# A change to a kernel

A Trainium2 kernel in raw Bass. Each change is traced through the code before it is run; then its result is given, and at the end why.

## The inputs

From the reference program:

~~~python
D_MODEL = 1024
BATCH = 1
SEQ = 2048
DEPTH = 1
D_MIX = D_MODEL
ATTN_WIDTH = D_MIX // 2
SSM_WIDTH = D_MIX - ATTN_WIDTH
QK_NOPE_DIM = 128
QK_ROPE_DIM = 64
V_HEAD_DIM = 128
N_ATTN_HEADS = ATTN_WIDTH // V_HEAD_DIM
Q_RANK = D_MODEL // 4
KV_RANK = D_MODEL // 8
ROPE_THETA = 10000.0
Q_BLOCK = 128
SSM_GROUP_CH = 16
SSM_GROUPS = SSM_WIDTH // SSM_GROUP_CH
SSM_STATE = 64
DT_MIN = 1e-3
DT_MAX = 1e-1
EPS = 1e-6
SPLITS = (Q_RANK, KV_RANK, QK_ROPE_DIM, ATTN_WIDTH, SSM_WIDTH, SSM_WIDTH)
D_IN = sum(SPLITS)
CTX_LEN = 256
GRID_W = 64
HEAD_DIM = 64
ATTN_HEADS = 8
ATTN_KV_HEADS = 2
GQA_GROUP = ATTN_HEADS // ATTN_KV_HEADS
RET_HEADS = 4
RET_QK_DIM = 64
RET_V_DIM = 128
ATTN_WIDTH_2 = ATTN_HEADS * HEAD_DIM
RET_WIDTH = RET_HEADS * RET_V_DIM
MIX_WIDTH = ATTN_WIDTH_2 + RET_WIDTH
PROJ_SIZES = (ATTN_WIDTH_2, ATTN_KV_HEADS * HEAD_DIM, ATTN_KV_HEADS * HEAD_DIM,
              RET_HEADS * RET_QK_DIM, RET_HEADS * RET_QK_DIM, RET_WIDTH, RET_WIDTH)
N_GROUPS = 4
def setup_inputs(seed=0):
    out = dict(first_inputs(seed))
    for name, value in second_inputs(seed + 1).items():
        if name != "x":
            out[name + "_2"] = value
    return out
def setup_inputs(seed=0):
    import zlib
    import numpy as np
    out = dict(_drawn_inputs(seed))
    spreads = {}
    factors = {'s5_lam_re': 64.0,
     'b_glu': 8.0,
     'ctx_2': 4.735,
     'c_ctx_2': 4.066,
     'b_ada_2': 6.044,
     'norm1_g_2': 5.173,
     'attn_q_norm_2': 8.0,
     'attn_k_norm_2': 8.0,
     'ret_gn_g_2': 8.0,
     'ret_gn_b_2': 8.0,
     'norm2_g_2': 4.031,
     'moe_b_grp_2': 8.0,
     'moe_b_exp_2': 27.973}
    for name, (base, spread) in spreads.items():
        noise = np.random.default_rng([zlib.crc32(name.encode()), seed]).standard_normal(out[name].shape)
        drawn = base * np.exp(spread * noise) if base else spread * noise
        out[name] = jnp.asarray(drawn.astype(out[name].dtype))
    for name, factor in factors.items():
        out[name] = (out[name] * factor).astype(out[name].dtype)
    return out
~~~

## The kernel

This version passes the check below. Parts that the changes do not touch are left out, as marked.

~~~python
import math
from contextlib import ExitStack
import numpy as np
import concourse.bass as bass
from concourse import mybir
F32 = mybir.dt.float32
I32 = mybir.dt.int32
F32R = mybir.dt.float32r
ALU = mybir.AluOpType
ACT = mybir.ActivationFunctionType
AX_X = mybir.AxisListType.X
ds = bass.ds
# ... lines 13 to 16 left out
SEQ = 2048
# ... lines 18 to 45 left out
def tiles(eng, n, body, last=1, up=None):
# ... lines 47 to 113 left out
def project_u(nc, I, D, C, E):
# ... lines 115 to 122 left out
    with ExitStack() as ctx:
# ... lines 124 to 154 left out
        S = {n: k.sem(n) for n in names}
        w_loaded = [k.sem(f"w_loaded{n}") for n in range(PIECES)]
        x_loaded, h_stored, gs_stored = ([k.sem(f"{n}{b}") for b in range(2)] for n in ("x_loaded", "h_stored", "gs_stored"))
# ... lines 158 to 162 left out
        def _(sp):
            w_view = I["w_in"].rearrange("(k p) n -> p k n", p=P)
            def load_x(t):
                if t >= 2:
                    sp.wait_ge(S["hT_ps"], 2 * (t - 1))
                sp.dma_start(X[t % 2][:], I["x"][t * P:(t + 1) * P, :]).then_inc(x_loaded[t % 2], 16)
# ... lines 169 to 276 left out
        def _(act):
            def square_sum(t):
                b = t % 2
                act.wait_ge(x_loaded[b], 16 * (t // 2 + 1))
# ... lines 281 to 554 left out
        S = {n: k.sem(n) for n in names}
# ... lines 556 to 959 left out
        S = {n: k.sem(n) for n in names}
# ... lines 961 to 1317 left out
def s5(nc, I, D, C, M):
    TURNS = NG // HG
    HD2 = 2 * HG
    with ExitStack() as ctx:
        k = Kit(nc, ctx, "s5", C["spent"])
        d_col = k.sb("d_col", [P, NG])
        RING = 3
# ... lines 1325 to 1337 left out
        S = {n: k.sem(n) for n in names}
        x_loaded, t_loaded = ([k.sem(f"{n}{b}") for b in range(RING)] for n in ("x_loaded", "t_loaded"))
# ... lines 1340 to 1375 left out
        def load_inputs(eng, h, times):
            b = h % RING
            for t in times:
                eng.dma_start(X[b][t * GC:(t + 1) * GC, :, :], u_view[t, :, h * HG:(h + 1) * HG, :]).then_inc(x_loaded[b], 16)
# ... lines 1380 to 1431 left out
        def _(pe):
# ... lines 1433 to 1452 left out
            def states(h, j):
                b, r, n = h % 2, h % RING, HD2 * h + j
                if j == 0:
                    pe.wait_ge(S["w_moved"], USES * h + 4)
                    pe.wait_ge(x_loaded[r], 16 * T8 * (h // RING + 1))
# ... lines 1458 to 1561 left out
def mix_1(nc, I, D, C, M):
    with ExitStack() as ctx:
# ... lines 1564 to 1588 left out
        S = {n: k.sem(n) for n in names}
        loaded, x_loaded, stored, y_loaded = ([k.sem(f"{n}{b}") for b in range(2)] for n in ("loaded", "x_loaded", "stored", "y_loaded"))
# ... lines 1591 to 1603 left out
        def _(sp):
# ... lines 1605 to 1612 left out
            def load_x(t):
                sp.dma_start(XT[t.b][:], I["x"][t.tokens(), :]).then_inc(x_loaded[t.b], 16)
# ... lines 1615 to 1651 left out
        def _(dve):
# ... lines 1653 to 1664 left out
            def add_x(t):
                dve.wait_ge(S["tmp_ready"], t.i + 1)
                dve.wait_ge(x_loaded[t.b], 16 * t.n + 16)
# ... lines 1668 to 1859 left out
def project_2(nc, I, D, C, M):
    with ExitStack() as ctx:
# ... lines 1862 to 1885 left out
        S = {n: k.sem(n) for n in names}
        x_loaded = [M["x_first_loaded"], k.sem("x_loaded1")]
# ... lines 1888 to 1922 left out
        def _(sp):
# ... lines 1924 to 1926 left out
            def load_x(i, b, ctx_tile=False):
                src = I["ctx"][(i - NT) * P:(i - NT + 1) * P, :] if ctx_tile else D["x1"][ds(i * P, P), :]
                sp.dma_start(X[b][:], src).then_inc(x_loaded[b], 16)
# ... lines 1930 to 2017 left out
        def _(act):
            def square_sum(t):
                i, b = t.i, t.b
                act.wait_ge(x_loaded[b], 16 * t.n + 16)
# ... lines 2022 to 2172 left out
def attention_2(nc, I, C, D, M):
# ... lines 2174 to 2179 left out
    RING, LAG = 6, 4
# ... lines 2181 to 2184 left out
    with ExitStack() as ctx:
# ... lines 2186 to 2195 left out
        PH, PL = (k.sb(n, [P, RING, QW], F32R) for n in ("PH", "PL"))
# ... lines 2197 to 2206 left out
        S = {n: k.sem(n) for n in names}
# ... lines 2208 to 2212 left out
        def _(sp):
# ... lines 2214 to 2227 left out
            for n in range(SURE, NB + 1):
# ... lines 2229 to 2237 left out
            sp.wait_ge(S["yb_zeroed"], 16 * (NB + 1 - SURE))
# ... lines 2239 to 2449 left out
        S = {n: k.sem(n) for n in names}
# ... lines 2451 to 2678 left out
NE = NGRP * EPG
DE = 512
NL = NGRP + NE
NB = 2 * SEQ // P + NE - 1
NBT = NB + 3
# ... lines 2684 to 2687 left out
def mix_2(nc, I, D, C, M):
    with ExitStack() as ctx:
# ... lines 2690 to 2709 left out
        S = {n: k.sem(n) for n in names}
        loaded, a_loaded, x_loaded, stored = ([k.sem(f"{n}{b}") for b in range(2)] for n in ("loaded", "a_loaded", "x_loaded", "stored"))
# ... lines 2712 to 2721 left out
        def _(sp):
# ... lines 2723 to 2731 left out
            def load_x(t):
                sp.dma_start(X1[t.b][:], D["x1"][t.tokens(), :]).then_inc(x_loaded[t.b], 16)
# ... lines 2734 to 2863 left out
        def _(dve):
# ... lines 2865 to 2879 left out
            def tile(t):
# ... lines 2881 to 2889 left out
                dve.wait_ge(x_loaded[b], 16 * t.n + 16)
# ... lines 2891 to 2911 left out
def dispatch(nc, I, D, C, M):
    with ExitStack() as ctx:
# ... lines 2914 to 2926 left out
        cnt, nblk, last, start = (k.sb(n, [P, NE]) for n in "cnt nblk last start".split())
# ... lines 2928 to 2932 left out
        in_block = k.sb("in_block", [P, 2 * NT, NB + 1], F32R)
# ... lines 2934 to 2937 left out
        S = {n: k.sem(n) for n in names}
# ... lines 2939 to 2966 left out
        def _(pe):
# ... lines 2968 to 2975 left out
            for q in range(4):
                pe.wait_ge(S["rows_in"], q + 1)
                for j in range(8 * q, 8 * q + 8):
                    mm = pe.matmul(ps[:, 0:NB + 1], in_row[:, j, :], in_block[:, j, :], start=j == 0, stop=j == 2 * NT - 1)
            mm.then_inc(S["listed"], 1)
        @block.vector
        def _(dve):
# ... lines 2983 to 3049 left out
            shape = [P, 2 * NT, NB + 1]
            tt(in_block[:], bcast(flat(of_block).unsqueeze(2), shape), bcast(blocks_c[:, 0:NB + 1].unsqueeze(1), shape), ALU.is_equal)
            for n in range(2):
                d = dve.tensor_tensor(in_block[:, n * NT:(n + 1) * NT, :], in_block[:, n * NT:(n + 1) * NT, :],
                                      bcast(token[:].unsqueeze(2), [P, NT, NB + 1]), ALU.mult)
            d.then_inc(S["tokens_in"], 1)
            for q in range(4):
                js = slice(8 * q, 8 * q + 8)
                dve.tensor_tensor(in_row[:, js, :], bcast(flat(of_row)[:, js].unsqueeze(2), [P, 8, P]), bcast(rows[:].unsqueeze(1), [P, 8, P]),
                                  ALU.is_equal).then_inc(S["rows_in"], 1)
            do(dve.tensor_copy(M["dest"][:], dest[:]))
            tt(M["block_new2"][0:1, 2:NBT], blk[0:1, 2:NBT], blk[0:1, 0:NBT - 2], ALU.is_gt)
            tt(M["block_new"][0:1, 1:NBT], blk[0:1, 1:NBT], blk[0:1, 0:NBT - 1], ALU.is_gt)
            do(dve.tensor_scalar(pairs[:], last[:, NE - 1:NE], 0.5, 0.25 - 1.0, ALU.mult, ALU.add))
            do(dve.tensor_scalar(pairs[:], pairs[:], ROUND, None, ALU.add))
            do(dve.tensor_scalar(pairs[:], pairs[:], ROUND, None, ALU.subtract))
            do(dve.tensor_copy(M["pairs_in_use"][:], pairs[:]))
            do(dve.memset(M["slots"][:, NB + 1:NBT], SEQ))
            dve.wait_ge(S["listed"], 1)
            dve.tensor_scalar(M["slots"][:, 0:NB + 1], ps[:, 0:NB + 1], float(SEQ), None, ALU.add).then_inc(S["slots_ready"], 1)
def load_residual(sp, D, M, n):
    rows = D["x2"].rearrange("(n p) d -> p n d", p=P)
    sp.dma_start(M["X2"][n][:].rearrange("p (n d) -> p n d", d=DM), rows[:, 4 * n:4 * n + 4, :]).then_inc(M["x2_loaded"][n], 16)
def experts(nc, I, D, C, M):
    with ExitStack() as ctx:
        k = Kit(nc, ctx, "e", C["spent"])
        KD = DE // P
        kinds = ("gate", "up", "down")
        W = M["W"]
        WH = {n: k.sb(f"{n}_high", [P, KC * DE], F32R) for n in kinds}
        WL = {n: k.sb(f"{n}_low", [P, KC * DE], F32R) for n in kinds}
        XG = M["XG"]
        XH, XL = ([k.sb(f"{n}{b}", [P, KC, P], F32R) for b in range(2)] for n in ("XH", "XL"))
        TH, HH = k.sb("TH", [P, DE]), k.sb("HH", [P, KD, P])
        HTH, HTL = (k.sb(n, [P, KD, P], F32R) for n in ("HTH", "HTL"))
        Y = [k.sb(f"Y{b}", [P, DM]) for b in range(2)]
        pT = k.ps("pT", (P, 2, BANK))
        pG, pU, pH = k.ps("pG"), k.ps("pU"), k.ps("pH")
        pD = k.ps("pD", (P, 2, BANK))
        names = "turn t_ps xt_high xt_low g_ps u_ps th_ready silu_ready hh_ready ht_ps ht_high ht_low d_ps y_ready".split()
        S = {n: k.sem(n) for n in names}
        w_high, w_low = ({n: k.sem(f"{what}_{n}") for n in kinds} for what in ("w_high", "w_low"))
        w_loaded = {n: [k.sem(f"w_loaded_{n}{b}") for b in range(len(W[n]))] for n in kinds}
        x_loaded, stored = M["rows_gathered"], [k.sem(f"stored{b}") for b in range(2)]
        block = ctx.enter_context(nc.Block())
        in_use = ((SURE - 1) // 2, NB // 2, M["pairs_in_use"][0:1, 0:1])
        view = {"gate": I["moe_w_gate"].rearrange("e (p k) n -> p e (k n)", p=P),
                "up": I["moe_w_up"].rearrange("e (p k) n -> p e (k n)", p=P),
                "down": I["moe_w_down"].rearrange("e (p k) n -> p e (k n)", p=P)}
        def after(t):
            return Tile(t.i + 1, 1 - t.b, t.n + t.b)
        def raw(n, t):
            return W[n][t.b if n == "up" else 0]
        def raw_loaded(n, t):
            return (w_loaded["up"][t.b], 16 * t.n + 16) if n == "up" else (w_loaded[n][0], 16 * t.i + 16)
        @block.sync
        def _(sp):
            wait = waiting_sp(sp, S["turn"])
            for b in range(2):
                sp.sem_inc(stored[b], 16)
            def load(n, t, free=None):
                e = sp.value_load(M["block_expert"][0:1, ds(t.i, 1)], min_val=0, max_val=NE - 1)
                changed = M["block_new2" if n == "up" else "block_new"]
                new = None if isinstance(t.i, int) and t.i < len(W[n]) else sp.value_load(changed[0:1, ds(t.i, 1)], min_val=0, max_val=1)
                if free is not None:
                    wait(w_low[n], free)
                sp.dma_start(raw(n, t)[:].unsqueeze(1), view[n][:, ds(e, 1), :], cond=new).then_inc(raw_loaded(n, t)[0], 16)
            def store(t):
                wait(S["y_ready"], t.i + 2)
                sp.dma_start(D["yb"][ds(t.i * P, P), :], Y[t.b][:]).then_inc(stored[t.b], 16)
            for n in ("gate", "up"):
                sp.wait_ge(M["first_loaded"][n], 16)
                sp.sem_inc(w_loaded[n][0], 16)
            load("gate", tile_at(1), 1)
            def tile(t):
                i = t.i
                load("down", t, None if t.first else i)
                load("up", after(t), None if t.first else i)
                if not t.first:
                    store(t.before())
                load("gate", Tile(i + 2, t.b, t.n + 1), i + 2)
            pairs = tiles_in_use(sp, *in_use, tile)
            last = last_in_use(pairs)
            wait(w_loaded["gate"][0], 16 * last.i + 48)
            wait(w_low["gate"], last.i + 2)
            load_residual(sp, D, M, 0)
            wait(w_loaded["up"][0], 16 * pairs + 32)
            wait(w_loaded["up"][1], 16 * pairs + 16)
            wait(w_low["up"], last.i + 1)
            load_residual(sp, D, M, 1)
# ... lines 3140 to 3145 stand in the diff
        def _(pool):
            k.clear_spent(pool)
            for i in range(2, NB + 2):
                pool.wait_ge(S["t_ps"], i - 1)
                pool.wait_ge(x_loaded[i % 2], 16 * (i // 2))
                gather(pool, D, M, i)
            pool.wait_ge(x_loaded[0], 16 * (NB // 2 + 2))
            pool.wait_ge(x_loaded[1], 16 * (NB // 2 + 1))
        @block.tensor
        def _(pe):
            def transposed(t):
                pe.wait_ge(x_loaded[t.b], 16 * t.n + 16)
                for c in range(KC):
                    tr = pe.transpose(pT[:, c // 4, (c % 4) * P:(c % 4 + 1) * P], XG[t.b][:, c * P:(c + 1) * P], C["ident"][:])
                tr.then_inc(S["t_ps"], 1)
            def gate_up(t, bank, n, x, w, first=False, last=False):
                for c in range(KC):
                    mm = pe.matmul(bank[:], x[t.b][:, c, :], w[n][:, c * DE:(c + 1) * DE], start=first and c == 0, stop=last and c == KC - 1)
                return mm
            def hidden_transposed(t):
                pe.wait_ge(S["hh_ready"], t.i + 1)
                for c in range(KD):
                    tr = pe.transpose(pH[:, c * P:(c + 1) * P], HH[:, c, :], C["ident"][:])
                tr.then_inc(S["ht_ps"], 1)
            def down(t):
                i = t.i
                pe.wait_ge(S["ht_high"], i + 1)
                pe.wait_ge(w_high["down"], i + 1)
                pe.wait_ge(S["y_ready"], i + 1)
                def product(x, w, first=False, last=False):
                    for h in range(2):
                        for c in range(KD):
                            cols = slice(c * DM + h * BANK, c * DM + (h + 1) * BANK)
                            mm = pe.matmul(pD[:, h, :], x[:, c, :], w["down"][:, cols], start=first and c == 0, stop=last and c == KD - 1)
                    return mm
                product(HTH, WH, first=True)
                pe.wait_ge(w_low["down"], i + 1)
                product(HTH, WL)
                pe.wait_ge(S["ht_low"], i + 1)
                product(HTL, WH, last=True).then_inc(S["d_ps"], 1)
            def tile(t):
                i = t.i
                pe.wait_ge(S["xt_high"], i + 1)
                pe.wait_ge(w_high["gate"], i + 1)
                if not t.first:
                    pe.wait_ge(S["silu_ready"], i)
                gate_up(t, pG, "gate", XH, WH, first=True)
                if not t.first:
                    hidden_transposed(t.before())
                pe.wait_ge(S["xt_low"], i + 1)
                gate_up(t, pG, "gate", XL, WH)
                pe.wait_ge(w_low["gate"], i + 1)
                gate_up(t, pG, "gate", XH, WL, last=True).then_inc(S["g_ps"], 1)
                transposed(after(t))
                if not t.first:
                    down(t.before())
                pe.wait_ge(w_high["up"], i + 1)
                gate_up(t, pU, "up", XH, WH, first=True)
                gate_up(t, pU, "up", XL, WH)
                pe.wait_ge(w_low["up"], i + 1)
                gate_up(t, pU, "up", XH, WL, last=True).then_inc(S["u_ps"], 1)
            def skipped(j):
                pe.wait_ge(S["t_ps"], 2 * j + 3)
                pe.sem_inc(S["t_ps"], 2)
            pe.sem_inc(S["d_ps"], 1)
            transposed(tile_at(0))
            last = last_in_use(tiles_in_use(pe, *in_use, tile, skipped))
            hidden_transposed(last)
            down(last)
        @block.scalar
        def _(act):
            def high(n, t):
                act.wait_ge(*raw_loaded(n, t))
                act.activation(WH[n][:], raw(n, t)[:], ACT.Copy).then_inc(w_high[n], 1)
            def move(t):
                act.wait_ge(S["t_ps"], t.i + 1)
                act.activation(XH[t.b][:].rearrange("p a b -> p (a b)"), pT[:].rearrange("p a b -> p (a b)"), ACT.Copy).then_inc(S["xt_high"], 1)
            def move_hidden(t):
                act.wait_ge(S["ht_ps"], t.i + 1)
                act.wait_ge(S["d_ps"], t.i + 1)
                act.activation(HTH[:].rearrange("p a b -> p (a b)"), pH[:], ACT.Copy).then_inc(S["ht_high"], 1)
            def results(t):
                act.wait_ge(stored[t.b], 16 * t.n + 16)
                act.wait_ge(S["d_ps"], t.i + 2)
                act.activation(Y[t.b][:], pD[:].rearrange("p a b -> p (a b)"), ACT.Copy).then_inc(S["y_ready"], 1)
            def tile(t):
                i = t.i
                if not t.first:
                    act.wait_ge(S["u_ps"], i)
                high("up", t)
                if not t.first:
                    move_hidden(t.before())
                act.wait_ge(S["g_ps"], i + 1)
                if not t.first:
                    act.wait_ge(S["silu_ready"], i)
                act.activation(TH[:], pG[:], ACT.Tanh, scale=0.5).then_inc(S["th_ready"], 1)
                high("gate", after(t))
                move(after(t))
                if not t.first:
                    results(t.before())
                high("down", t)
            act.sem_inc(S["y_ready"], 1)
            high("gate", tile_at(0))
            move(tile_at(0))
            last = last_in_use(tiles_in_use(act, *in_use, tile))
            move_hidden(last)
            results(last)
            act.wait_ge(S["y_ready"], last.i + 2)
            act.dma_start(D["yb"][ds(last.i * P, P), :], Y[last.b][:]).then_inc(stored[last.b], 16)
        @block.vector
        def _(dve):
            by_chunk = lambda x: x[:].rearrange("p (q c) -> p c q", c=KD)
            def low(n, t):
                dve.wait_ge(w_high[n], t.i + 1)
                dve.tensor_tensor(WL[n][:], raw(n, t)[:], WH[n][:].bitcast(F32), ALU.subtract).then_inc(w_low[n], 1)
            def move(t):
                dve.wait_ge(S["xt_high"], t.i + 1)
                flat = lambda x: x[:].rearrange("p a b -> p (a b)")
                dve.tensor_tensor(flat(XL[t.b]), flat(pT), flat(XH[t.b]).bitcast(F32), ALU.subtract).then_inc(S["xt_low"], 1)
            def move_hidden(t):
                dve.wait_ge(S["ht_high"], t.i + 1)
                flat = lambda x: x[:].rearrange("p a b -> p (a b)")
                dve.tensor_tensor(flat(HTL), pH[:], flat(HTH).bitcast(F32), ALU.subtract).then_inc(S["ht_low"], 1)
            def tile(t):
                i = t.i
                if not t.first:
                    move_hidden(t.before())
                low("up", t)
                dve.wait_ge(S["th_ready"], i + 1)
                dve.scalar_tensor_tensor(HH[:], by_chunk(TH), 1.0, by_chunk(pG), ALU.add, ALU.mult).then_inc(S["silu_ready"], 1)
                low("gate", after(t))
                move(after(t))
                dve.wait_ge(S["silu_ready"], i + 1)
                dve.wait_ge(S["u_ps"], i + 1)
                dve.scalar_tensor_tensor(HH[:], HH[:], 0.5, by_chunk(pU), ALU.mult, ALU.mult).then_inc(S["hh_ready"], 1)
                low("down", t)
            low("gate", tile_at(0))
            move(tile_at(0))
            last = last_in_use(tiles_in_use(dve, *in_use, tile))
            move_hidden(last)
def combine(nc, I, D, C, M, out):
    with ExitStack() as ctx:
        k = Kit(nc, ctx, "c", C["spent"])
        DEEP = 8
        gate, final_g = k.sb("gate", [P, DM]), k.sb("final_g", [P, DM])
        Y1, Y2 = ([k.sb(f"{n}{b}", [P, DM]) for b in range(DEEP)] for n in ("Y1", "Y2"))
        X2 = [space[:, c * DM:(c + 1) * DM] for space in M["X2"] for c in range(4)]
        junk = k.sb("junk", [P, DM])
        diagonal = [k.sb(f"diagonal{n}", [P, NT, P]) for n in range(2)]
        pS = [k.ps(f"pS{n}", (P, 2, BANK)) for n in range(3)]
        ssq, std, rstd = (k.sb(n, [P, NT]) for n in ("ssq", "std", "rstd"))
        names = "loaded_c diagonal_ready sum_ready gated x3_ready ssq_done std_ready rstd_ready out_ready".split()
        S = {n: k.sem(n) for n in names}
        y1_loaded, y2_loaded, stored = ([k.sem(f"{n}{b}") for b in range(DEEP)] for n in ("y1_loaded", "y2_loaded", "stored"))
        block = ctx.enter_context(nc.Block())
        @block.sync
        def _(sp):
            def store(i):
                sp.wait_ge(S["out_ready"], i + 1)
# ... lines 3305 to 3311 stand in the diff
                sp.wait_ge(stored[b], 16 * (NT // DEEP))
        @block.gpsimd
        def _(pool):
            for i in range(NT):
                b = i % DEEP
                if i >= DEEP:
                    pool.wait_ge(S["sum_ready"], i - DEEP + 1)
                pool.indirect_dma_start(out=Y2[b][:], out_offset=None, in_=D["yb"],
                                        in_offset=bass.IndirectOffsetOnAxis(ap=M["dest"][:, 1, i:i + 1], axis=0)).then_inc(y2_loaded[b], 16)
                if i >= DEEP:
                    pool.wait_ge(stored[b], 16 * (i // DEEP))
                pool.indirect_dma_start(out=Y1[b][:], out_offset=None, in_=D["yb"],
                                        in_offset=bass.IndirectOffsetOnAxis(ap=M["dest"][:, 0, i:i + 1], axis=0)).then_inc(y1_loaded[b], 16)
        @block.scalar
        def _(act):
            def norm(i):
                act.wait_ge(S["x3_ready"], i + 1)
                act.activation(junk[:], X2[i], ACT.Square, accum_out=ssq[:, i:i + 1]).then_inc(S["ssq_done"], 1)
                act.wait_ge(S["ssq_done"], i + 1)
                act.activation(std[:, i:i + 1], ssq[:, i:i + 1], ACT.Sqrt, bias=C["eps"][:], scale=1 / DM).then_inc(S["std_ready"], 1)
            for i in range(NT):
                for n in range(2):
                    d = act.activation(diagonal[n][:, i, :], C["ident"][:], ACT.Copy, scale=M["weights"][:, n, i:i + 1])
                d.then_inc(S["diagonal_ready"], 1)
            for i in range(NT):
                norm(i)
        @block.tensor
        def _(pe):
            for i in range(NT):
                b = i % DEEP
                pe.wait_ge(S["diagonal_ready"], i + 1)
                if i >= len(pS):
                    pe.wait_ge(S["gated"], i - len(pS) + 1)
                pe.wait_ge(y1_loaded[b], 16 * (i // DEEP + 1))
                for h in range(2):
                    cols = slice(h * BANK, (h + 1) * BANK)
                    pe.matmul(pS[i % len(pS)][:, h, :], diagonal[0][:, i, :], Y1[b][:, cols], start=True, stop=False)
                pe.wait_ge(y2_loaded[b], 16 * (i // DEEP + 1))
                for h in range(2):
                    cols = slice(h * BANK, (h + 1) * BANK)
                    mm = pe.matmul(pS[i % len(pS)][:, h, :], diagonal[1][:, i, :], Y2[b][:, cols], start=False, stop=True)
                mm.then_inc(S["sum_ready"], 1)
        @block.vector
        def _(dve):
            def finish(i):
                b = i % DEEP
                dve.wait_ge(S["std_ready"], i + 1)
                dve.reciprocal(rstd[:, i:i + 1], std[:, i:i + 1]).then_inc(S["rstd_ready"], 1)
                dve.wait_ge(S["rstd_ready"], i + 1)
                dve.scalar_tensor_tensor(Y1[b][:], X2[i], rstd[:, i:i + 1], final_g[:], ALU.mult, ALU.mult).then_inc(S["out_ready"], 1)
            dve.wait_ge(S["loaded_c"], 32)
            for i in range(NT):
                b = i % DEEP
                dve.wait_ge(S["sum_ready"], i + 1)
                dve.tensor_tensor(Y1[b][:], pS[i % len(pS)][:].rearrange("p a b -> p (a b)"), gate[:], ALU.mult).then_inc(S["gated"], 1)
                dve.wait_ge(S["gated"], i + 1)
                dve.wait_ge(M["x2_loaded"][i // 4], 16)
                dve.tensor_tensor(X2[i], Y1[b][:], X2[i], ALU.add).then_inc(S["x3_ready"], 1)
                if i:
                    finish(i - 1)
            finish(NT - 1)
def block_pair_kernel(nc, I, out):
    D = {}
    for name, rows, cols in (
        ("qn", H1 * DN, SEQ), ("kn", H1 * DN, SEQ), ("qr", H1 * RD, SEQ), ("kr", P, SEQ), ("v", SEQ, AW), ("ga", SEQ, AW),
        ("gs", SW, SEQ), ("u", SW, SEQ), ("y", SW, SEQ), ("ao", SEQ, AW), ("x1", SEQ, DM), ("gates", P, NROWS * DM),
        ("va", SEQ + CTX, KA), ("vr", HR * P, (NT + NC2) * RV), ("gr", HR * P, (NT + NC2) * RV), ("krt", HR * P, (NT + NC2) * HD),
        ("qka", QA + KA, SEQ + CTX), ("qkr", 2 * RQ, SEQ + CTX), ("ao2", QA, SEQ), ("ret", HR * P, NT * RV), ("x2", SEQ, DM),
        ("h", SEQ, DM), ("yb", (NB + 1) * P, DM), ("tv", NT * P, GB * POWERS * GC), ("tu", NT * P, GB * POWERS * GC),
        ("w_in_2", DM, PROJ), ("w_out", DM, DM), ("hh", DM, DM * 2), ("hl", DM, DM * 2), ("cos", NT * P, HG * NCH), ("sin", NT * P, HG * NCH),
    ):
        D[name] = nc.dram_tensor("between_" + name, [rows, cols], F32, kind="Internal").ap()
    with ExitStack() as ctx:
        spent = []
        k = Kit(nc, ctx, "all", spent)
        C = {"spent": spent, "ident": k.sb("ident", [P, P]), "ones": k.sb("ones", [P, P]), "eps": k.sb("eps", [P, 1]),
             "one": k.sb("one", [P, 1]), "half_pi": k.sb("half_pi", [P, 1]), "mag8": k.sb("mag8", [P, NDG]), "half_sign": k.sb("half_sign", [P, 1])}
        M = {"mod": k.sb("mod", [P, 2 * KC, 2]), "cs": k.sb("cs", [P, KC, 2])}
        C["loaded"] = k.sem("loaded")
        with ExitStack() as projection:
# ... lines 3392 to 3450 left out
    I = {n: c(inp[n][0]) for n in ("x", "w_in", "w_uq", "w_ukv", "w_glu", "w_out")}
# ... lines 3452 to 3488 left out
        I[n] = c(inp[n + "_2"][0])
# ... lines 3490 to 3514 left out
    I = {n: nc.dram_tensor("in_" + n, a.shape, mybir.dt.from_np(a.dtype), kind="ExternalInput").ap() for n, a in arrays.items()}
# ... lines 3516 to 3519 left out
~~~

## The check

Each version is built for the chip and then run in the instruction-level simulator with its race detector on. The run must end, and the outputs must be finite and agree with the reference within bounds. A version can fail by a data race, a semaphore race, a deadlock, NaN or inf, wrong values, a read of memory that it has not written, or a refusal by the build. The simulator fills memory that was never written with NaN and refuses most reads of bytes that still belong to an earlier tile.

## Change 1, to the kernel above

~~~diff
--- before.py
+++ after.py
@@ -3140,6 +3140,7 @@
             load_residual(sp, D, M, 2)
             wait(w_loaded["down"][0], 16 * last.i + 16)
             wait(w_low["down"], last.i + 1)
+            load_residual(sp, D, M, 3)
             for b in range(2):
                 wait(stored[b], 16 * pairs + 32)
         @block.gpsimd
@@ -3147,7 +3148,6 @@
             k.clear_spent(pool)
             for i in range(2, NB + 2):
                 pool.wait_ge(S["t_ps"], i - 1)
-                pool.wait_ge(x_loaded[i % 2], 16 * (i // 2))
                 gather(pool, D, M, i)
             pool.wait_ge(x_loaded[0], 16 * (NB // 2 + 2))
             pool.wait_ge(x_loaded[1], 16 * (NB // 2 + 1))
@@ -3305,7 +3305,6 @@
                 sp.dma_start(out[i * P:(i + 1) * P, :], Y1[i % DEEP][:]).then_inc(stored[i % DEEP], 16)
             sp.dma_start(gate[:], D["gates"][:, 3 * DM:4 * DM]).then_inc(S["loaded_c"], 16)
             sp.dma_start(final_g[:], I["final_g"]).then_inc(S["loaded_c"], 16)
-            load_residual(sp, D, M, 3)
             for i in range(NT):
                 store(i)
             for b in range(DEEP):
~~~

### Trace

1. Diff by hunk.
 - Hunk 1: `load_residual(sp, D, M, 3)` joins the end of the expert sync queue. It writes `M["X2"][3]`, reads `D["x2"]` and increments `M["x2_loaded"][3]` by 16.
 - Hunk 2: the Pool loop loses `pool.wait_ge(x_loaded[i % 2], 16 * (i // 2))` before `gather(pool, D, M, i)`. It touches `XG[i % 2]` and `rows_gathered[i % 2]`.
 - Hunk 3: the old call of `load_residual(sp, D, M, 3)` leaves `combine`.

2. Hunk 1: which bytes does X2[3] occupy? The allocation is left out. Each X2 space is 4·1024·4 = 16 KiB per partition. A raw weight tile is also 16 KiB (8·512·4 for gate and up, 4·1024·4 for down). Loads 0 and 1 follow the gate waits and the up waits, with load 2 after those; four spaces match gate, two up and down. The new load stands behind `wait(w_loaded["down"][0], 16 * last.i + 16)` and `wait(w_low["down"], last.i + 1)`.

3. Are those counts complete for down? One down load per tile 0..last.i gives 16·(last.i+1), which equals the wait. `low("down", t)` waits for `w_high`, so `w_low` at last.i+1 means both ACT's and DVE's reads of the raw tile have ended. If X2[3] is the down tile, the load is ordered. No printed line shows another placement.

4. Hunks 1 and 3, the reader: `dve.wait_ge(M["x2_loaded"][i // 4], 16)` still sees exactly one increment for index 3. Loads 0 to 2 already read `D["x2"]` in this same phase, so the source is written by then.

5. Hunk 2: does `t_ps` stand in for the removed wait? For a tile that is run, `transposed(t)` starts with `pe.wait_ge(x_loaded[t.b], 16 * t.n + 16)`. For i = 2, `t_ps >= 1` means tile 0 was transposed, after x_loaded[0] ≥ 16, which is the removed value 16·(2//2). For i = 11, `t_ps >= 10` means tile 9 was transposed, after x_loaded[1] ≥ 80 = 16·(11//2). On run tiles the removed wait is implied.

6. `t_ps` has a second source: `skipped(j)` does `pe.wait_ge(S["t_ps"], 2 * j + 3)` and `pe.sem_inc(S["t_ps"], 2)`. The final `wait(stored[b], 16 * pairs + 32)`, with 16 preset, gives pairs+1 tiles per buffer, so tiles 0 to 2·pairs+1 are run. Pair j is then tiles 2j+2 and 2j+3. Before the first skip, transposes 0..2j+2 are done and `t_ps` = 2j+3, matching the wait. This path waits for no `x_loaded`.

7. Skip pair j as the first skipped. At `t_ps` = 2j+3, gathers up to i = 2j+4 may be issued; gather 2j+4 follows transpose 2j+2, which is ordered. Gather 2j+3 went into XG[1] and no transpose ever reads it. The skip raises `t_ps` to 2j+5, so gathers 2j+5 and 2j+6 pass. Gather 2j+5 writes XG[1] while 2j+3 may be in flight; 2j+6 writes XG[0] while 2j+4 may be. Before the change, x_loaded[1] ≥ 16·(j+2) held 2j+5 until 2j+3 had landed.

8. Does the Pool queue order them? The Trainium skill's DMA page says two DMAs through the same engine or queue are not ordered in their writes, and that the completion semaphore is the ordering available. `gather`'s body is left out; the printed loop holds only the `t_ps` wait.

9. Is a second skipped-range gather reached? Gathers end at NB+1. The final Pool counts NB//2+2 and NB//2+1 fit odd NB, say 2m+1, with j up to m−1. Skipping only j = m−1 would allow gather 2m+3, beyond NB+1 = 2m+2, so one skip is harmless. Skipping j = m−2 too allows gathers 2m+1 and 2m+2, both real and unordered against 2m−1 and 2m. Two skipped pairs suffice. NB = 32 + NE − 1 is the worst case, needing nearly every expert to have a partial block placed unfavourably; ordinary routing leaves several pairs unused.

10. Could it be a hang or semaphore race instead? The last two Pool waits need the full sum of all gathers, so they end and cannot pass early. PE waits on `x_loaded` only for run tiles, before the overlap begins. Neither arises first.

11. Weighing: the residual move closes by step 3. The dropped wait was the only printed order between successive gathers into one XG buffer once PE skips tiles. The forecast is a write-write data race on XG, provided at least two pairs are unused; wrong values would not follow, since no transpose reads those rows.

Verdict before the run: it fails with a data race (chance of passing: 13 in 100).

### Result

The version failed with a data race.

~~~text
RaceCondition: Single-core race (core 0)
WRITE(w_XG1) without proper synchronization with prior op WRITE(w_XG1) that updates w_rows_gathered1 to 384, but this WRITE only waited on w_rows_gathered1 >= 368 since its last clear or decrement (18 increments before that are not counted). Both are SDMA packets (numbered per (queue, engine) ring, over the whole run, in the order their producers registered them): prior is packets on SWDGE queue 0 (qPoolDynamic) engines 0,1,2,3,4,5,6,7,8,9,10,11,12,13,14,15 (#47 on engine 0); current is packets on SWDGE queue 0 (qPoolDynamic) engines 0,1,2,3,4,5,6,7,8,9,10,11,12,13,14,15 (#49 on engine 0): sam [cut]
Prior Instruction I-28236 :  PL DMACopy out=[dt.float32@w_XG1_set:[[1024, 128], [1, 1024]]] in=[dt.float32@between_h_set:[[1024, 2048], [1, 1024]], dt.int32@all_slots_set+47:[[66, 128], [1, 1]], R[Pool_val_2047_28234]] queue=qPoolDynamic mode=Copy oob_is_err=False cce_op=AluOpType.bypass single_packet=False ant_dge_precooked=False  update:S[w_rows_gathered1]+=16
Current Instruction I-28244 :  PL DMACopy out=[dt.float32@w_XG1_set:[[1024, 128], [1, 1024]]] in=[dt.float32@between_h_set:[[1024, 2048], [1, 1024]], dt.int32@all_slots_set+49:[[66, 128], [1, 1]], R[Pool_val_2047_28242]] queue=qPoolDynamic mode=Copy oob_is_err=False cce_op=AluOpType.bypass single_packet=False ant_dge_precooked=False  update:S[w_rows_gathered1]+=16
~~~

## Trying a fix

Step 7 found it: j = 22, gather 49 writes `w_XG1` while gather 47, due at 384, may be in flight; 368 covers only gather 45. The message is cut after its ring numbers. Restoring the Pool wait orders both `XG` buffers on run and skipped tiles.

~~~diff
--- before.py
+++ after.py
@@ -3149,4 +3149,5 @@
             for i in range(2, NB + 2):
                 pool.wait_ge(S["t_ps"], i - 1)
+                pool.wait_ge(x_loaded[i % 2], 16 * (i // 2))
                 gather(pool, D, M, i)
             pool.wait_ge(x_loaded[0], 16 * (NB // 2 + 2))
~~~

For i = 49 the restored wait asks for 384, which includes gather 47; for i = 2 it asks for 16, already due from tile 0's gather, so no deadlock follows. The early load of `M["X2"][3]` stays. Its risk is placement, which the left-out allocation decides: the space is likely the raw down tile, whose loads and reads have ended by then. One increment still serves the vector wait. A fault hidden there is possible but unlikely. Chance of passing: 90 in 100.

The patched version passed the check.

The pass confirms that the restored wait removes the race, with `load_residual(sp, D, M, 3)` still early; the patched version was not run on a chip. "368 covers only gather 45" is false: it counts every odd gather up to 45. The patch cures the fault by taking back the removal of the Pool wait, so only the early load is left of the change. Waits on both `x_loaded` counts in `skipped(j)`, before its `sem_inc`, could serve instead; that version was not run. The place of `X2[3]` was a guess from left-out lines. The patched version differs from the kernel above only by the moved load, so its pass tests the move alone.

## Why change 1 failed

The rule is the Trainium skill's, on its DMA page: DMAs on one queue are not ordered in their writes, and only a full completion count orders them. Before the change, `pool.wait_ge(x_loaded[i % 2], 16 * (i // 2))` gave that order between successive gathers into one buffer, whether PE ran the tile or skipped it.

On a chip (not run) the overlap looks harmless. No transpose reads tiles 47 and later, and the closing Pool waits, 528 and 512, need every gather landed.

The trace in hindsight. The forecast was right, and step 7 decided it. The result settles step 9's guess about routing: skipping began at j = 22, so with an end at NB//2 = 31 pairs 22 to 30 are skipped, more than the two required. It also settles step 8's doubt about the left-out `gather` body, since no further wait on `x_loaded` stood in the way. Step 10 is false where it says that PE waits on `x_loaded` only for run tiles: `transposed(after(t))` of tile 45, the last one run, waits for tile 46, which is not run. That wait still comes before the first skip, so the forecast stands. Steps 2 and 3 rested on the unprinted placement of `X2`. The patched version passed with the moved load in it, which agrees with them but does not show where `X2[3]` lies.

To carry over. When a DMA's completion wait is removed because a consumer's semaphore implies it, check every increment of that semaphore, including those on skipped iterations, for one that is not ordered after that completion.
